# A change to a kernel

A Trainium2 kernel in Tile. Each change is traced through the code before it is run; then its result is given, and at the end why.

## The inputs

From the reference program:

~~~python
D_MODEL = 1024
BATCH = 1
SEQ = 256
DEPTH = 2
DEC_BATCH = 8
DEC_SEQ = 8
PAST_LEN = 1024
PAGE_SIZE = 128
MIX_W = D_MODEL
SSD_W = MIX_W // 2
SSD_HD = 64
SSD_H = SSD_W // SSD_HD
SSD_N = 128
SSD_G = 2
SSD_CONV = 4
SSD_CHUNK = 128
SSD_CONV_DIM = SSD_W + 2 * SSD_G * SSD_N
POOL_W = MIX_W // 4
POOL_WINDOWS = (2, 4, 8, 16)
POOL_GC = POOL_W // len(POOL_WINDOWS)
POOL_KEEP = max(POOL_WINDOWS) - 1
NSA_W = MIX_W // 4
NSA_HD = 64
NSA_H = NSA_W // NSA_HD
CMP_STRIDE = 16
CMP_LEN = 2 * CMP_STRIDE
CMP_HID = 2 * NSA_HD
SLC_BLOCK = 64
N_SELECT = 16
WINDOW = 512
Q_BLOCK = 128
ROPE_DIM = NSA_HD // 4
ROPE_THETA = 500000.0
D_FF = 4 * D_MODEL
FFN_CONV = 3
RMS_EPS = 1e-6
OFF_Z = SSD_W
OFF_XBC = OFF_Z + SSD_CONV_DIM
OFF_DT = OFF_XBC + SSD_H
OFF_POOL = OFF_DT + POOL_W
OFF_Q = OFF_POOL + NSA_W
OFF_KV = OFF_Q + 6 * NSA_HD
IN_W = OFF_KV + 3 * NSA_H
IN_SPLITS = (OFF_Z, OFF_XBC, OFF_DT, OFF_POOL, OFF_Q, OFF_KV)
kernel_name = 'hymba_ssd_pool_nsa_decode_step'
~~~

The reference program's inputs, by name, type and shape:

~~~text
x_prompt: float32 [1, 256, 1024]
x_sample: float32 [8, 8, 1024]
cache_nsa_kv: float32 [2, 80, 128, 4, 64]
page_table: int32 [8, 8]
state_nsa_win: float32 [2, 8, 512, 2, 64]
state_ssd_conv: float32 [2, 8, 3, 1024]
state_ssm: float32 [2, 8, 8, 64, 128]
state_pool: float32 [2, 8, 15, 256]
state_ffn_conv: float32 [2, 8, 2, 4096]
norm_mix_pre: float32 [2, 1024]
w_in: float32 [2, 1024, 2452]
ssd_conv_w: float32 [2, 4, 1024]
ssd_conv_b: float32 [2, 1024]
ssd_dt_bias: float32 [2, 8]
ssd_a_log: float32 [2, 8]
ssd_d: float32 [2, 8]
ssd_norm: float32 [2, 512]
pool_w: float32 [2, 4, 64, 64]
pool_scale: float32 [2, 256]
nsa_pe_k: float32 [2, 32, 64]
nsa_pe_v: float32 [2, 32, 64]
nsa_w1_k: float32 [2, 32, 64, 128]
nsa_w1_v: float32 [2, 32, 64, 128]
nsa_w2_k: float32 [2, 128, 64]
nsa_w2_v: float32 [2, 128, 64]
w_out: float32 [2, 1024, 1024]
norm_mix_post: float32 [2, 1024]
norm_ffn_pre: float32 [2, 1024]
ffn_w_gate: float32 [2, 1024, 4096]
ffn_w_val: float32 [2, 1024, 4096]
ffn_conv_w: float32 [2, 3, 4096]
ffn_conv_b: float32 [2, 4096]
ffn_w_down: float32 [2, 4096, 1024]
norm_ffn_post: float32 [2, 1024]
~~~

## The kernel

This version passes the check below. Parts that the changes do not touch are left out, as marked.

~~~python
import numpy as np
D, T, L = 1024, 320, 2
TOK = [(0, 128), (128, 128), (256, 64)]
NEG = -1.0e30
EPS = 1e-6
_o = 0
for _n, _w in (("ID", 128), ("ONE", 128), ("TRI", 128), ("TRIU", 128), ("TRIS", 64), ("TRIUS", 64), ("GM", 128), ("SEL", 256), ("REP", 192),
               ("CAU", 128), ("CMP", 32), ("HS", 12), ("NEW", 8), ("WOLD", 8), ("COS", 24), ("SIN", 24), ("RW", 2),
               ("IC", 32), ("J1", 14), ("BM", 4)):
    globals()["C_" + _n] = _o
    _o += _w
NCST = _o
V_MPRE, V_MPOST, V_FPRE, V_FPOST, V_CW, V_CB, V_SN, V_PS, V_FW, V_FB, V_D, V_DTB, V_AL = (
    0, 8, 16, 24, 32, 64, 72, 76, 78, 174, 206, 210, 218)
NV = 226
OUTS = {
    "o_y": (128, 8, 320), "o_rows": (2, 128, 3, 384), "o_winold": (2, 8, 504, 128),
    "o_conv": (2, 128, 8, 27), "o_ssp": (2, 128, 512), "o_sss": (2, 128, 8, 512),
    "o_pool": (2, 128, 2, 135), "o_ffn": (2, 128, 32, 18),
}
def constants():
    f = np.float32
# ... lines 23 to 61 left out
def prep(a):
    cc = np.ascontiguousarray
    A = {}
# ... lines 65 to 67 left out
    vec, wg, wd, wna, wnb, w1, w2, pw = [], [], [], [], [], [], [], []
# ... lines 69 to 79 left out
        def group(w):
            g.append(w.reshape(8, 128, 2, 128).transpose(2, 1, 0, 3).reshape(2, 128, 1024))
# ... lines 82 to 132 left out
    rs = rows[:, :64, 2].reshape(L, 8, 8, 6, 64)
# ... lines 134 to 143 left out
def build(ctx, tc, nc, A):
# ... lines 145 to 148 left out
    AF, OP = mybir.ActivationFunctionType, mybir.AluOpType
    X, XY = mybir.AxisListType.X, mybir.AxisListType.XY
    PE, DVE, ACT, POOL, SP = nc.tensor, nc.vector, nc.scalar, nc.gpsimd, nc.sync
    def pool(n, b, **k):
        return ctx.enter_context(tc.tile_pool(name=n, bufs=b, **k))
    one = pool("one", 1)
    raw_p = pool("raw", 3)
    wh_p = pool("wh", 3)
    wl_p = pool("wl", 2)
    xn_p = pool("xn", 1)
    w8_p = pool("w8", 6)
# ... lines 160 to 167 left out
    s2 = pool("s2", 2)
# ... lines 169 to 173 left out
    def n2(shape, name):
        return n2_p.tile(shape, F32, name=name, tag="n2")
    def d2(name):
        return d2_p.tile([128, 512], F32, name=name, tag="d2")
    def tmp(name):
        return tmp_p.tile([128, 455], F32, name=name, tag="tmp")
    def pairs(name, n=2):
        ts = [A_p.tile([128, 2, T], F32, name=name, tag="A") for _ in range(n)]
        return ts, [ts[i // 2][:, i % 2] for i in range(2 * n)]
    def n1(name):
        return n1_p.tile([128, 128], F32, name=name, tag="n1")
    def d1(name, dt=F32):
        return d1_p.tile([128, 256], dt, name=name, tag="d1")
    def io(name, n):
        return io_p.tile([128, 270], F32, name=name, tag="io")[:, :n]
    def nst(name):
        return ns.tile([128, 512], F32, name=name, tag="ns")
    def sdt(name):
        return sd.tile([128, 512], F32, name=name, tag="sd")
    xd = dram.tile([128, 8, T], F32, name="xd")
    def load_x(src):
        ts, x = pairs("x", 4)
        for i in range(4):
            SP.dma_start(ts[i], src[:, 2 * i:2 * i + 2])
        return x
    x = load_x(A["xT"])
    cst = one.tile([128, NCST], F32, name="cst")
    pt = one.tile([1, 64], I32, name="pt")
    ident = cst[:, C_ID:C_ID + 128]
    ones = cst[:, C_ONE:C_ONE + 128]
    def mm(out, l, r, start=True, stop=True):
        return PE.matmul(out, l, r, start=start, stop=stop, skip_group_check=True)
    def transpose(out, in_):
        k = in_.shape[0]
        return PE.transpose(out, in_, ident[:k, :k])
    def tt(eng, out, a, b, op):
        return eng.tensor_tensor(out, a, b, op)
    def samp(ap, w, o, n):
        return ap.rearrange("p (b w) -> p b w", w=w)[:, :, o:o + n]
    def b8(ap):
        return ap.rearrange("p (b q) -> p b q", q=8)
    def hp(a):
        return a.rearrange("p (h d) -> p h d", h=8)
    def rms(S, width):
        ps = sdt("ss")
        for j, (t0, n) in enumerate(TOK):
            mm(ps[:n, j:j + 1], S[:, t0:t0 + n], ones[:, 0:1])
        v = s2.tile([128, 3], F32, name="ms", tag="ms")
        POOL.memset(v, 1.0)
        DVE.tensor_scalar(v[:, 0:2], ps[:, 0:2], 1.0 / width, EPS, op0=OP.mult, op1=OP.add)
        DVE.tensor_scalar(v[:64, 2:3], ps[:64, 2:3], 1.0 / width, EPS, op0=OP.mult, op1=OP.add)
        y = s2.tile([128, 3], F32, name="rs", tag="rs")
        t = s2.tile([128, 3], F32, name="rt", tag="rt")
        DVE.tensor_scalar(y.bitcast(I32), v.bitcast(I32), -0.5, 1597463007.0, op0=OP.mult, op1=OP.add)
        for _ in range(3):
            tt(DVE, t, y, y, OP.mult)
            DVE.scalar_tensor_tensor(t, t, -0.5, v, op0=OP.mult, op1=OP.mult)
            DVE.scalar_tensor_tensor(y, t, 1.5, y, op0=OP.add, op1=OP.mult)
        pb = sdt("rb")
        for j, (t0, n) in enumerate(TOK):
            dg = tmp("dg")[:, :128]
            DVE.tensor_scalar(dg[:n, :n], ident[:n, :n], y[:n, j:j + 1], None, op0=OP.mult)
            mm(pb[:, t0:t0 + n], ones[:n, :], dg[:n, :n])
        rb = s2.tile([128, T], F32, name="rb", tag="rb")
        ACT.activation(rb, pb[:, :T], AF.Copy)
        return y, rb
    def split_into(h, lo, src):
        ACT.activation(h, src, AF.Copy)
        tt(DVE, lo, src, h.bitcast(F32), OP.subtract)
    def wsplit(src, width=1024):
        w = raw_p.tile([128, 1024], F32, name="raw", tag="raw")
        SP.dma_start(w[:, :width], src)
        h = wh_p.tile([128, 1024], F32R, name="wh", tag="wh")
        lo = wl_p.tile([128, 1024], F32R, name="wl", tag="wl")
        split_into(h[:, :width], lo[:, :width], w[:, :width])
        return h, lo
    def mtile(hl, xh, xl, step=128, off=0, slot=0):
        ps = (big, sd, ns)[slot].tile([128, 512], F32, name="mt", tag=("big", "sd", "ns")[slot])
        h, lo = hl
        n = len(xh)
        for k in range(n):
            s = slice(step * k + off, step * k + off + 128)
            mm(ps[:, :T], h[:, s], xh[k], start=k == 0, stop=False)
            mm(ps[:, :T], h[:, s], xl[k], start=False, stop=False)
            mm(ps[:, :T], lo[:, s], xh[k], start=False, stop=k == n - 1)
        return ps
    def sq_acc(S, src, first, eng):
        if first:
            ACT.activation(S, src, AF.Square)
        else:
            q = tmp("sq")[:, :T]
            ACT.activation(q, src, AF.Square)
            tt(eng, S, S, q, OP.add)
    def prenorm(x, wcol, vec, upd):
        xh = xn_p.tile([128, 8, T], F32R, name="xh", tag="xh")
        xl = xn_p.tile([128, 8, T], F32R, name="xl", tag="xl")
        S = s2.tile([128, T], F32, name="S", tag="S")
        for k in range(8):
            if upd is not None:
                upd(x, k)
            w = vec[:, wcol + k:wcol + k + 1]
            ACT.activation(xh[:, k], x[k], AF.Identity, scale=w)
            DVE.scalar_tensor_tensor(xl[:, k], x[k], w, xh[:, k].bitcast(F32), op0=OP.mult, op1=OP.subtract)
            sq_acc(S, x[k], k == 0, POOL if k % 2 else DVE)
        return [xh[:, k] for k in range(8)], [xl[:, k] for k in range(8)], S
    def updater(mixo, w, rb):
        def f(x, k):
            t = tmp("xt")[:, :T]
            DVE.scalar_tensor_tensor(t, mixo[k], w(k), rb, op0=OP.mult, op1=OP.mult)
            tt(POOL if k % 2 else DVE, x[k], x[k], t, OP.add)
        return f
    def gather(l, src, g):
        t = w8_p.tile([128, 16, 128], F32, name="cache", tag="w8")
        with tc.manual_schedule(engines={SP.engine}):
            for i in range(16):
                r = SP.value_load(pt[0:1, 16 * g + i:16 * g + i + 1], min_val=0, max_val=79)
                SP.dma_start(t[:, i], A[src][l, bass.ds(r, 1)].rearrange("o p c -> (o p) c"))
        return t
    def params(l):
        c = SimpleNamespace(l=l)
        c.vec = s2.tile([128, NV], F32, name="vec", tag="vec")
        SP.dma_start(c.vec, A["vec"][l])
        c.V = lambda i: c.vec[:, i:i + 1]
        return c
    def natural(c):
        l = c.l
        c.q2 = [A_p.tile([128, j, 256], F32, name="qn", tag="A") for j in (2, 1)]
        c.qn = [c.q2[0][:, 0], c.q2[0][:, 1], c.q2[1][:, 0]]
        c.gd = s1.tile([128, 3, 20], F32, name="gd", tag="gd")
        c.kvn = s1.tile([128, 3, 384], F32, name="kvn", tag="kvn")
        for t_ in (c.qn[2], c.gd[:, 2], c.kvn[:, 2]):
            POOL.memset(t_[64:128], 0.0)
        rn8 = s1.tile([128, 3], F32, name="rn8", tag="rn8")
        DVE.tensor_scalar(rn8, c.rn, 0.125, None, op0=OP.mult)
        for src, width in (("wna", 276), ("wnb", 384)):
            pss = [nst("nat") for _ in TOK]
            for k in range(8):
                if k % 2 == 0:
                    hh, ll = wsplit(A[src][l][:, k:k + 2].rearrange("p k c -> p (k c)"), 2 * width)
                s = slice((k % 2) * width, (k % 2) * width + width)
                for (t0, n), ps in zip(TOK, pss):
                    mm(ps[:n, :width], c.xh[k][:, t0:t0 + n], hh[:, s], start=k == 0, stop=False)
                    mm(ps[:n, :width], c.xl[k][:, t0:t0 + n], hh[:, s], start=False, stop=False)
                    mm(ps[:n, :width], c.xh[k][:, t0:t0 + n], ll[:, s], start=False, stop=k == 7)
            for j, ((t0, n), ps) in enumerate(zip(TOK, pss)):
                if src == "wna":
                    ACT.activation(c.qn[j][:n], ps[:n, :256], AF.Copy, scale=rn8[:n, j:j + 1])
                    DVE.tensor_scalar(c.gd[:n, j], ps[:n, 256:276], c.rn[:n, j:j + 1], None, op0=OP.mult)
                else:
                    ACT.activation(c.kvn[:n, j], ps[:n, :384], AF.Copy, scale=c.rn[:n, j:j + 1])
    def rope(t, j0, nj, heads, stride):
        co = cst[:, C_COS + 8 * j0:C_COS + 8 * (j0 + nj)].rearrange("p (j d) -> p j d", j=nj)
        si = cst[:, C_SIN + 8 * j0:C_SIN + 8 * (j0 + nj)].rearrange("p (j d) -> p j d", j=nj)
        v = t.rearrange("p j (h s) -> p j h s", s=stride)
# ... lines 328 to 337 left out
    def gates_dt(c):
        c.gt = gt = s1.tile([128, 3, 12], F32, name="gt", tag="gt")
        ACT.activation(gt, c.gd[:, :, 0:12], AF.Exp, scale=-1.0)
        DVE.tensor_scalar(gt, gt, 1.0, None, op0=OP.add)
        DVE.reciprocal(gt, gt)
        sh = [128, 3, 8]
        xd, e_, dn, s_, q_, dt, an = [s1.tile(sh, F32, name=n, tag=n) for n in ("xd", "e_", "dn", "s_", "q_", "dt", "an")]
# ... lines 345 to 348 left out
        DVE.tensor_scalar(dn, e_, 2.0, None, op0=OP.add)
# ... lines 350 to 355 left out
        DVE.scalar_tensor_tensor(dn, dn, 1.0, s_, op0=OP.add, op1=OP.mult)
        DVE.tensor_scalar(xd, xd, 0.0, None, op0=OP.max)
        DVE.scalar_tensor_tensor(dt, dn, 2.0, xd, op0=OP.mult, op1=OP.add)
        ea = s1.tile([128, 8], F32, name="ea", tag="ea")
        ACT.activation(ea, c.vec[:, V_AL:V_AL + 8], AF.Exp)
        DVE.scalar_tensor_tensor(an, dt, -1.0, ea[:, None, :].to_broadcast(sh), op0=OP.mult, op1=OP.mult)
        c.dt, c.an = dt, an
    def xbc(c):
        l, V = c.l, c.V
        _, c.xsT = pairs("xsT")
        _, c.BC = pairs("BC")
        scv = io("scv", 192).rearrange("p (m b k) -> p m b k", m=8, b=8)
        SP.dma_start(scv, A["s_conv"][l])
        ocv = io("ocv", 216).rearrange("p (m k) -> p m k", m=8)
        for m in range(8):
            ps = mtile(wsplit(A["wg"][l, m // 2, m % 2]), c.xh, c.xl)
            ext = tmp("ext")
            es = ext[:, 259:347]
            POOL.memset(ext[:, 0:3], 0.0)
            POOL.tensor_copy(samp(es, 11, 0, 3), scv[:, m])
            tt(DVE, ext[:, 3:259], ps[:, 0:256], c.rb[:, 0:256], OP.mult)
            tt(DVE, samp(es, 11, 3, 8), b8(ps[:, 256:T]), b8(c.rb[:, 256:T]), OP.mult)
            POOL.tensor_copy(ocv[:, m, 0:3], ext[:, 256:259])
            POOL.tensor_copy(ocv[:, m, 3:27].rearrange("p (b k) -> p b k", k=3), samp(es, 11, 8, 3))
            cv = tmp("cv")
            DVE.tensor_scalar(cv[:, 0:344], ext[:, 0:344], V(V_CW + 4 * m), None, op0=OP.mult)
            for k in range(1, 4):
                DVE.scalar_tensor_tensor(cv[:, 0:344], ext[:, k:k + 344], V(V_CW + 4 * m + k), cv[:, 0:344],
                                         op0=OP.mult, op1=OP.add)
            dst = c.xsT[m] if m < 4 else c.BC[m - 4]
            ACT.activation(dst[:, 0:256], cv[:, 0:256], AF.Silu, bias=V(V_CB + m))
            ACT.activation(b8(dst[:, 256:T]), samp(cv[:, 259:347], 11, 0, 8), AF.Silu, bias=V(V_CB + m))
        SP.dma_start(A["o_conv"][l], ocv)
    def zgate(c):
        _, c.sz = pairs("sz")
        for m in range(4):
            ps = mtile(wsplit(A["wg"][c.l, 4 + m // 2, m % 2]), c.xh, c.xl)
            tt(DVE, c.sz[m], ps[:, :T], c.rb, OP.mult)
            ACT.activation(c.sz[m], c.sz[m], AF.Silu)
    def pooling(c):
        l = c.l
        spl = io("spl", 240).rearrange("p (m b k) -> p m b k", m=2, b=8)
        SP.dma_start(spl, A["s_pool"][l])
        opl = io("opl", 270).rearrange("p (m k) -> p m k", m=2)
        ic = cst[:, C_IC:C_IC + 32].rearrange("p (m t) -> p m t", m=2)
        lo_, hi_ = slice(0, 64), slice(64, 128)
        c.pld = []
        for m in range(2):
            ps = mtile(wsplit(A["wg"][l, 6, m]), c.xh, c.xl)
            pex, ua, ub, pld = tmp("pex"), tmp("ua"), tmp("ub"), tmp("pld")
            es = pex[:, 271:455]
            POOL.memset(pex[:, 0:15], 0.0)
            POOL.tensor_copy(samp(es, 23, 0, 15), spl[:, m])
            tt(DVE, pex[:, 15:271], ps[:, 0:256], c.rb[:, 0:256], OP.mult)
            tt(DVE, samp(es, 23, 15, 8), b8(ps[:, 256:T]), b8(c.rb[:, 256:T]), OP.mult)
            POOL.tensor_copy(opl[:, m, 0:15], pex[:, 256:271])
            POOL.tensor_copy(opl[:, m, 15:135].rearrange("p (b k) -> p b k", k=15), samp(es, 23, 8, 15))
            tt(POOL, ua[:, 1:455], pex[:, 1:455], pex[:, 0:454], OP.add)
            if m == 0:
                tt(POOL, ub[hi_, 3:455], ua[hi_, 3:455], ua[hi_, 1:453], OP.add)
            else:
                tt(POOL, ub[:, 3:455], ua[:, 3:455], ua[:, 1:453], OP.add)
                tt(POOL, ua[:, 7:455], ub[:, 7:455], ub[:, 3:451], OP.add)
                tt(POOL, ub[hi_, 15:455], ua[hi_, 15:455], ua[hi_, 7:447], OP.add)
            tt(POOL, ua[lo_, 15:31], ua[lo_, 15:31], ic[lo_, m], OP.mult)
            tt(POOL, ub[hi_, 15:31], ub[hi_, 15:31], ic[hi_, m], OP.mult)
            for r, s in ((lo_, ua), (hi_, ub)):
                rw = cst[r, C_RW + m:C_RW + m + 1]
                DVE.scalar_tensor_tensor(pld[r, 0:256], s[r, 15:271], rw, pex[r, 15:271], op0=OP.mult, op1=OP.subtract)
                DVE.scalar_tensor_tensor(b8(pld[r, 256:T]), samp(s[r, 271:455], 23, 15, 8), rw,
                                         samp(pex[r, 271:455], 23, 15, 8), op0=OP.mult, op1=OP.subtract)
            c.pld.append(pld)
        SP.dma_start(A["o_pool"][l], opl)
    def pool_out(c):
        for m in range(2):
            ps = sdt("pl")
            mm(ps[:, :T], c.w2[:, 160 + 128 * m:288 + 128 * m], c.pld[m][:, :T])
            s = c.V(V_PS + m)
            ACT.activation(c.mh[:, 4 + m], ps[:, :T], AF.Copy, scale=s)
            DVE.scalar_tensor_tensor(c.ml[:, 4 + m], ps[:, :T], s, c.mh[:, 4 + m].bitcast(F32),
                                     op0=OP.mult, op1=OP.subtract)
    CH = [(0, 128, C_TRI, C_TRIU), (128, 128, C_TRI, C_TRIU), (256, 64, C_TRIS, C_TRIUS)]
    def ssd(c):
        l, V, an, dt, xsT, BC = c.l, c.V, c.an, c.dt, c.xsT, c.BC
        ps = sdt("ac")
        acn = s1.tile([128, 3, 16], F32, name="acn", tag="acn")
        POOL.memset(acn[64:128, 2], 0.0)
        for i, (t0, n, tri, triu) in enumerate(CH):
            mm(ps[:n, 16 * i:16 * i + 8], cst[:n, tri:tri + n], an[:n, i])
            mm(ps[:n, 16 * i + 8:16 * i + 16], cst[:n, triu:triu + n], an[:n, i])
        DVE.tensor_copy(acn[:, 0:2], ps[:, 0:32].rearrange("p (c k) -> p c k", c=2))
        DVE.tensor_copy(acn[:64, 2], ps[:64, 32:48])
        dte = s1.tile([128, 3, 8], F32, name="dte", tag="dte")
        ACT.activation(dte, acn[:, :, 8:16], AF.Exp)
        S0 = None
        for i, (t0, n, tri, triu) in enumerate(CH):
            ts = slice(t0, t0 + n)
            Gt = [A_p.tile([128, 4, 128], F32, name="G", tag="A") for _ in range(2)]
            Et = [A_p.tile([128, 4, 128], F32, name="E", tag="A") for _ in range(2)] if i else None
            El = s2.tile([128, 8, 8], F32, name="El", tag="El") if i else None
            for hh in range(2):
                pa = sdt("abc")
                for h in range(4):
                    lh = an[:n, i, 4 * hh + h:4 * hh + h + 1].to_broadcast([n, 128])
                    mm(pa[:, 128 * h:128 * h + n], lh, cst[:n, tri:tri + n])
                for h in range(4):
                    DVE.tensor_scalar(Gt[hh][:n, h, :n], pa[:n, 128 * h:128 * h + n],
                                      acn[:n, i, 4 * hh + h:4 * hh + h + 1], 0.0, op0=OP.subtract, op1=OP.min)
                if i:
                    ACT.activation(Et[hh][:, :, :n], pa.rearrange("p (h s) -> p h s", h=4)[:, :, :n], AF.Exp)
                    POOL.tensor_copy(El[:, 4 * hh:4 * hh + 4, 0:1] if i == 1 else El[:, 4 * hh:4 * hh + 4],
                                     Et[hh][:, :, 127:128] if i == 1 else Et[hh][:, :, 7:64:8])
                ACT.activation(Gt[hh][:n, :, :n], Gt[hh][:n, :, :n], AF.Exp)
            pc = sdt("cb")
            for g in range(2):
                mm(pc[:n, 128 * g:128 * g + n], BC[g][:, ts], BC[2 + g][:, ts])
# ... lines 472 to 480 left out
            xdt = A_p.tile([128, 512], F32, name="xdt", tag="A")
            xde = A_p.tile([128, 512], F32, name="xde", tag="A")
# ... lines 483 to 516 left out
            else:
# ... lines 518 to 521 left out
                for q in range(2):
# ... lines 523 to 525 left out
                    bs = A_p.tile([128, 256], F32R, name="bs", tag="A")
                    ACT.activation(bs[:96], pr[:96, 0:256], AF.Copy)
                    tt(DVE, bs[64:96], pr[64:96, 0:256], bs[64:96].bitcast(F32), OP.subtract)
                    pr = sdt("rx_")
                    mm(pr[:96], rep, xde[:64])
                    xs = A_p.tile([128, 512], F32R, name="xs", tag="A")
                    ACT.activation(xs[:96], pr[:96], AF.Copy)
                    tt(DVE, xs[32:64], pr[32:64], xs[32:64].bitcast(F32), OP.subtract)
                    h0 = []
                    ph = sdt("yoh")
                    for j in range(4):
                        h = d2("h0")
                        h0.append(h)
                        SP.dma_start(h, A["s_ssm"][l][:, 4 * q + j])
                        for g in range(2):
                            mm(ph[32 * j:32 * j + 32, 256 * g:256 * g + 256],
                               csp[:, g, 8 * (4 * q + j):8 * (4 * q + j) + 32], h[:, 256 * g:256 * g + 256])
                        bm = d1("bm", F32R)[:96]
                        DVE.tensor_scalar(bm, bs[:96].bitcast(F32), cst[:96, C_BM + j:C_BM + j + 1], None, op0=OP.mult)
                        pn = sdt("sn")
                        for g in range(2):
                            mm(pn[:, 256 * g:256 * g + 256], bm[:, 128 * g:128 * g + 128], xs[:96, 256 * g:256 * g + 256])
                        hn = d2("hn")
                        tt(POOL, hp(hn), hp(h), El[:, :, 4 * q + j:4 * q + j + 1].to_broadcast([128, 8, 64]), OP.mult)
                        tt(DVE, hn, hn, pn, OP.add)
                        SP.dma_start(A["o_sss"][l][:, 4 * q + j], hn)
                    yo = d2("yo")
                    ACT.activation(yo, ph, AF.Copy)
                    py = sdt("yot")
                    for m in range(4):
                        transpose(py[:, 128 * m:128 * m + 128], yo[:, 128 * m:128 * m + 128])
                    yof = d1("yof")[:, :128].rearrange("p (m t) -> p m t", m=4)
                    sl = slice(256 + 32 * q, 288 + 32 * q)
                    for hf in range(2):
                        r = slice(64 * hf, 64 * hf + 64)
                        for k in range(2):
                            pv = py[r, 256 * k:256 * k + 256].rearrange("p (m j i) -> p m j i", m=2, j=4)[:, :, :, 0:8]
                            ev = Et[k][r, hf::2, 32 * q:32 * q + 32]
                            tt(DVE, yof[r, 2 * k:2 * k + 2].rearrange("p m (j i) -> p m j i", i=8), pv,
                               ev.rearrange("p m (j i) -> p m j i", i=8), OP.mult)
                    for m in range(4):
                        tt(POOL, xsT[m][:, sl], xsT[m][:, sl], yof[:, m], OP.add)
    def ssd_norm(c):
        ys = c.xsT
        S = s2.tile([128, T], F32, name="S", tag="S")
        for m in range(4):
            tt(POOL, ys[m], ys[m], c.sz[m], OP.mult)
            sq_acc(S, ys[m], m == 0, DVE)
        _, rs = rms(S, 512)
        for m in range(4):
            DVE.scalar_tensor_tensor(ys[m], ys[m], c.V(V_SN + m), rs, op0=OP.mult, op1=OP.mult)
            split_into(c.mh[:, m], c.ml[:, m], ys[m])
    def load_w1(c):
        c.w2 = s1.tile([128, 416], F32, name="w2", tag="w2")
        SP.dma_start(c.w2, A["w2"][c.l])
        ck = s1.tile([128, 4, 80], F32, name="ckT", tag="ckT")
        c.ckT = [ck[0:64], ck[64:128]]
        c.cvb = [s1.tile([80, 4, 64], F32, name="cvb", tag=f"cvb{g}") for g in range(2)]
        c.w1 = []
        for kv in range(2):
            w = w8_p.tile([128, 16, 128], F32, name="w1", tag="w8")
            SP.dma_start(w, A["w1"][c.l, kv].rearrange("p (k c) -> p k c", k=16))
            c.w1.append(w)
    def enc_bias(c):
        c.hb = s1.tile([128, 2], F32, name="hb", tag="hb")
        ps = nst("hb")
        for kv in range(2):
            for kk in range(16):
                o = 128 + 16 * kv + kk
                mm(ps[:, kv:kv + 1], c.w1[kv][:, kk], c.w2[:, o:o + 1], start=kk == 0, stop=kk == 15)
        DVE.tensor_copy(c.hb, ps[:, 0:2])
    def compress(c, units, chs=None):
        l = c.l
        for gg in units:
            g, b0 = gg // 2, 2 * (gg % 2)
            ch = chs.pop(0) if chs else gather(l, "ccmp", gg)
            chv = ch.rearrange("p a c -> p (a c)").rearrange("p (b c s) -> p b c s", b=2, s=16)
            hT = n2([128, 512], "hT")[:, :320].rearrange("p (v b c) -> p v b c", v=2, b=2)
            POOL.memset(hT, 0.0)
            for kv in range(2):
                ps = nst("cs")
                pv = ps[:, 0:126].rearrange("p (b c) -> p b c", b=2)
                for kk in range(16):
                    hi, k8 = kk // 8, kk % 8
                    mm(pv, c.w1[kv][:, kk], chv[:, :, hi:hi + 63, 2 * k8 + kv], start=kk == 0, stop=kk == 15)
                ACT.activation(hT[:, kv, :, 8:71], pv, AF.Gelu_apprx_tanh, bias=c.hb[:, kv:kv + 1])
            ps = nst("cks")
            r = slice(64 * g, 64 * g + 64)
            mm(ps[r, 0:160], c.w2[:, 0:64], hT[:, 0].rearrange("p b c -> p (b c)"))
            ACT.activation(c.ckT[g][:, b0:b0 + 2].rearrange("p b c -> p (b c)"), ps[r, 0:160], AF.Copy)
            ps = nst("cvs")
            for b in range(2):
                mm(ps[:80, 64 * b:64 * b + 64], hT[:, 1, b], c.w2[:, 64:128])
            ACT.activation(c.cvb[g][:, b0:b0 + 2].rearrange("p b c -> p (b c)"), ps[:80, 0:128], AF.Copy)
    def nsa_prep(c):
        l, kvn, qn = c.l, c.kvn, c.qn
        pcl = n2([128, 2, 8, 16], "pcl")
        c.KT = KT = s1.tile([64, 528], F32, name="KT", tag="KT")
# ... lines 624 to 656 left out
        ps = nst("ckp")
        mm(ps[:64, 0:16], c.w2[:, 0:64], hc[:, 0, 0:16])
        DVE.tensor_copy(KT[:, 256:272], ps[:64, 0:16])
        ps = nst("cvp")
# ... lines 661 to 663 left out
        c.cvd = s1.tile([128, 4, 64], F32, name="cvd", tag="cvd")
# ... lines 665 to 668 left out
        c.qsT = s1.tile([128, 8, 4, 8], F32, name="qsT", tag="qsT")
        ps = nst("qsT")
# ... lines 671 to 674 left out
        c.nT = A_p.tile([128, 2, T], F32, name="nT", tag="A")
# ... lines 676 to 688 left out
    def prompt_scores(c, qt):
        nb = qt + 1
        Sx = w8_p.tile([128, 4, 512], F32, name="Sx", tag="w8")
# ... lines 692 to 707 left out
        nm = s2.tile([128, 3, 4], F32, name="nm", tag="nm")
        sx = s2.tile([128, 3, 4], F32, name="sx", tag="sx")
# ... lines 710 to 733 left out
    def prompt_out(c, qt):
        kvn, nb, Sx, Pc = c.kvn, qt + 1, c.Sx[qt], c.Pc[qt]
        ps = nst("pct")
# ... lines 737 to 739 left out
        with tc.manual_schedule(engines={PE.engine}):
# ... lines 741 to 744 left out
            for h in range(4):
# ... lines 746 to 749 left out
                PT = n2([128, 512], "PT")
# ... lines 751 to 760 left out
    def sample_load(c, g):
        c.ws[g] = [wv_p.tile([128, 4, 256], F32, name=n, tag=n) for n in ("wk", "wv")]
        for kv in range(2):
            SP.dma_start(c.ws[g][kv], A["wst"][c.l, kv][:, 4 * g:4 * g + 4])
        c.sl[g] = []
        for t in [gather(c.l, "cslc", 2 * g + i) for i in range(2)]:
            c.sl[g] += [t[:, 0:8], t[:, 8:16]]
    def sample_scores(c, g):
        l, qsT, ws, sl = c.l, c.qsT, c.ws[g], c.sl[g]
        Ps = c.Ps[g] = w8_p.tile([128, 1616], F32, name="Ps", tag="w8")
        pC, pD = nst("sC"), nst("sD")
        o = [slice(32 * b, 32 * b + 32) for b in range(4)]
        B = range(4)
# ... lines 774 to 780 left out
        nm = s2.tile([128, 3], F32, name="nms", tag="nms")
        sx = s2.tile([128, 3], F32, name="sxs", tag="sxs")
# ... lines 783 to 786 left out
        imp = s2.tile([128, 14], F32, name="imp", tag="imp")
# ... lines 788 to 792 left out
        mn = s2.tile([128, 2], F32, name="mn", tag="mn")
        sj = s2.tile([128, 16], F32, name="sj", tag="sj")
# ... lines 795 to 812 left out
        pg = nst("gs")
        mm(pg[:, 0:12], cst[:64, C_SEL + 128 * g:C_SEL + 128 * g + 128], c.gt[:64, 2])
        gs = s1.tile([128, 12], F32, name="gs", tag="gs")
        gr = s1.tile([128, 3], F32, name="gr", tag="gr")
# ... lines 817 to 826 left out
    def sample_out(c, g):
        Ps, ws, sl = c.Ps[g], c.ws[g], c.sl[g]
        o = [slice(32 * b, 32 * b + 32) for b in range(4)]
        B = range(4)
        srcs = [Ps[:, 128 * a:128 * a + 128] for a in range(8)] + [Ps[:, 1104 + 128 * k:1232 + 128 * k] for k in range(4)]
        srcs += [Ps[:, 1024:1104]]
        pO = nst("Os")
        for i0 in range(0, 13, 4):
            ps = nst("pTs")
            PT = n2([128, 4, 128], "PT")
            cnt = min(4, 13 - i0)
            rows = 128 if i0 < 12 else 80
            for i in range(cnt):
                transpose(ps[:rows, 128 * i:128 * i + 128], srcs[i0 + i])
            v = ps[:rows, 0:128 * cnt].rearrange("p (i r) -> p i r", r=128)
            if i0 % 8:
                ACT.activation(PT[:rows, 0:cnt], v, AF.Copy)
            else:
                DVE.tensor_copy(PT[:rows, 0:cnt], v)
            for i in range(i0, i0 + cnt):
                for b in B:
                    if 8 <= i < 12:
                        v, r = ws[1][:, b, 64 * (i - 8):64 * (i - 8) + 64], 128
                    elif i < 8:
                        v, r = sl[b][:, i, 64:128], 128
                    else:
                        v, r = c.cvb[g][:, b], 80
                    mm(pO[o[b], 0:64], PT[:r, i - i0, o[b]], v, start=i == 0, stop=i == 12)
        os_ = n1("os_").rearrange("p (a d) -> p a d", a=2)
        ACT.activation(os_, pO[:, None, 0:64].to_broadcast([128, 2, 64]), AF.Copy)
        ps = nst("oT")
        transpose(ps[:, 0:128], os_.rearrange("p a d -> p (a d)"))
        t0 = 256 + 32 * g
        for hf in range(2):
            r = slice(64 * hf, 64 * hf + 64)
            DVE.tensor_copy(c.nT[r, :, t0:t0 + 32].rearrange("p m (b q) -> p m b q", q=8),
                            ps[r, 0:128].rearrange("p (b h q) -> p h b q", b=4, h=4)[:, hf::2])
    def out_proj(c):
        mhk, mlk = [c.mh[:, k] for k in KO], [c.ml[:, k] for k in KO]
        _, mixo = pairs("mixo", 4)
        S = s2.tile([128, T], F32, name="S", tag="S")
        for m in range(8):
            ps = mtile(wsplit(A["wg"][c.l, 7 + m // 2, m % 2]), mhk, mlk)
            ACT.activation(mixo[m], ps[:, :T], AF.Copy)
            sq_acc(S, ps[:, :T], m == 0, DVE)
        _, rb = rms(S, D)
        return updater(mixo, lambda k: c.V(V_MPOST + k), rb)
    def ffn(c, x, upd):
        l, V = c.l, c.V
        xh, xl, S = prenorm(x, V_FPRE, c.vec, upd)
        _, rb = rms(S, D)
        _, fo = pairs("fo", 4)
        acts = []
        def gate_val(m, sff, off):
            pg = mtile(wsplit(A["wg"][l, 11 + m, 0]), xh, xl, slot=ROT[2 * m % 8])
            ext = tmp("fext")
            es = ext[:, 258:338]
            POOL.memset(ext[:, 0:2], 0.0)
            POOL.tensor_copy(samp(es, 10, 0, 2), sff[:, m % 8])
            tt(DVE, ext[:, 2:258], pg[:, 0:256], rb[:, 0:256], OP.mult)
            tt(DVE, samp(es, 10, 2, 8), b8(pg[:, 256:T]), b8(rb[:, 256:T]), OP.mult)
            POOL.tensor_copy(off[:, m % 8, 0:2], ext[:, 256:258])
            POOL.tensor_copy(off[:, m % 8, 2:18].rearrange("p (b k) -> p b k", k=2), samp(es, 10, 8, 2))
            cv = tmp("fc")
            ACT.activation(cv[:, 0:336], ext[:, 0:336], AF.Identity, scale=V(V_FW + 3 * m), bias=V(V_FB + m))
            for k in (1, 2):
                DVE.scalar_tensor_tensor(cv[:, 0:336], ext[:, k:k + 336], V(V_FW + 3 * m + k), cv[:, 0:336],
                                         op0=OP.mult, op1=OP.add)
            ACT.activation(cv[:, 0:336], cv[:, 0:336], AF.Gelu_apprx_tanh)
            pv = mtile(wsplit(A["wg"][l, 11 + m, 1]), xh, xl, slot=ROT[(2 * m + 1) % 8])
            a = tmp("fa")[:, :T]
            tt(DVE, a, pv[:, :T], rb, OP.mult)
            tt(POOL, a[:, 0:256], a[:, 0:256], cv[:, 0:256], OP.mult)
            tt(POOL, b8(a[:, 256:T]), b8(a[:, 256:T]), samp(cv[:, 258:338], 10, 0, 8), OP.mult)
            hl = A_p.tile([128, 2, T], F32R, name="act", tag="A")
            split_into(hl[:, 0], hl[:, 1], a)
            acts.append((hl[:, 0], hl[:, 1]))
        S2 = s2.tile([128, T], F32, name="S", tag="S")
        def down(q):
            ks = acts[4 * q:4 * q + 4]
            for mg in range(4):
                hl = wsplit(A["wd"][l, 4 * q + mg])
                for m in (2 * mg, 2 * mg + 1):
                    ps = mtile(hl, [a[0] for a in ks], [a[1] for a in ks], 256, 128 * (m % 2), ROT[m])
                    if q == 0:
                        ACT.activation(fo[m], ps[:, :T], AF.Copy)
                    else:
                        tt(DVE, fo[m], fo[m], ps[:, :T], OP.add)
                    if q == 7:
                        sq_acc(S2, fo[m], m == 0, DVE)
        for q in range(9):
            if q < 8:
                if q % 2 == 0:
                    sff = io("sff", 128).rearrange("p (m b k) -> p m b k", m=8, b=8)
                    SP.dma_start(sff, A["s_ffn"][l][:, 4 * q:4 * q + 8])
                    off = io("off", 144).rearrange("p (m k) -> p m k", m=8)
                for i in range(4):
                    gate_val(4 * q + i, sff, off)
                if q % 2:
                    SP.dma_start(A["o_ffn"][l][:, 4 * q - 4:4 * q + 4], off)
            if q:
                down(q - 1)
        _, rb = rms(S2, D)
        return updater(fo, lambda k: V(V_FPOST + k), rb)
    KO = (4, 5, 6, 7, 0, 1, 2, 3)
    ROT = (0, 1, 2, 0, 1, 2, 1, 2)
    upd = None
    c = params(0)
    for l in range(L):
        c.xh, c.xl, S = prenorm(x, V_MPRE, c.vec, upd)
        if l == 0:
            SP.dma_start(cst, A["cst"])
        else:
            for k in range(8):
                SP.dma_start(xd[:, k], x[k])
        c.rn, c.rb = rms(S, D)
        c.Sx, c.Pc, c.Ps, c.ws, c.sl = [], [], {}, {}, {}
        natural(c)
        rope(c.q2[0], 0, 2, 4, 64)
        rope(c.q2[1], 2, 1, 4, 64)
        rope(c.kvn, 0, 3, 3, 128)
        SP.dma_start(A["o_rows"][l], c.kvn)
        gates_dt(c)
        if l == 0:
            SP.dma_start(pt, A["pt"])
            load_w1(c)
            enc_bias(c)
# ... lines 954 to 968 left out
            sample_out(c, 1)
        else:
            nsa_prep(c)
            new_rows(c)
# ... lines 973 to 977 left out
            prompt_out(c, 1)
            sample_load(c, 1)
            sample_scores(c, 1)
            sample_out(c, 0)
            sample_out(c, 1)
            xbc(c)
        ssd(c)
        zgate(c)
        pooling(c)
        c.mh = xn_p.tile([128, 8, T], F32R, name="mh", tag="xh")
        c.ml = xn_p.tile([128, 8, T], F32R, name="ml", tag="xl")
        pool_out(c)
        for m in range(2):
            split_into(c.mh[:, 6 + m], c.ml[:, 6 + m], c.nT[:, m])
        ssd_norm(c)
        SP.dma_start(A["o_winold"][l], A["wnat"][l][:, 8:512])
        upd = out_proj(c)
        x = load_x(xd if l else A["xT"])
        if l + 1 < L:
            n = params(l + 1)
            load_w1(n)
            enc_bias(n)
            compress(n, (0, 1))
        upd = ffn(c, x, upd)
        if l + 1 < L:
            compress(n, (2, 3))
            c = n
    for k in range(8):
        upd(x, k)
        SP.dma_start(A["o_y"][:, k], x[k])
def kernel(**inputs):
    from contextlib import ExitStack
# ... lines 1010 to 1012 left out
    from concourse.bass_utils import run_bass_kernel_spmd
    nc = bacc.Bacc("TRN2", target_bir_lowering=False, num_devices=1)
    arrays = prep(inputs)
    A = {n: nc.dram_tensor(n, v.shape, mybir.dt.from_np(v.dtype), kind="ExternalInput").ap() for n, v in arrays.items()}
    A.update({n: nc.dram_tensor(n, s, mybir.dt.float32, kind="ExternalOutput").ap() for n, s in OUTS.items()})
# ... lines 1018 to 1020 left out
    r = run_bass_kernel_spmd(nc, [arrays], core_ids=[0])
    return post(r.results[0])
~~~

## The check

Each version is built for the chip and then run in the instruction-level simulator with its race detector on. The run must end, and the outputs must be finite and agree with the reference within bounds. A version can fail by a data race, a semaphore race, a deadlock, NaN or inf, wrong values, a read of memory that it has not written, or a refusal by the build. The simulator fills memory that was never written with NaN and refuses most reads of bytes that still belong to an earlier tile. Tile gives a tile its slot at its first write; tiles of one tag take their slots in the order in which the code first writes them, while other ready work may be reordered; a deadlock over slots is found when the kernel is built.

## Change 1, to the kernel above

~~~diff
--- before.py
+++ after.py
@@ -214,10 +214,14 @@
         return ap.rearrange("p (b q) -> p b q", q=8)
     def hp(a):
         return a.rearrange("p (h d) -> p h d", h=8)
+    def ssum(ps, S, first=True, last=True):
+        for j, (t0, n) in enumerate(TOK):
+            mm(ps[:n, j:j + 1], S[:, t0:t0 + n], ones[:, 0:1], start=first and j == 0, stop=last)
     def rms(S, width):
-        ps = sdt("ss")
-        for j, (t0, n) in enumerate(TOK):
-            mm(ps[:n, j:j + 1], S[:, t0:t0 + n], ones[:, 0:1])
+        ps = S
+        if S.shape[1] == T:
+            ps = sdt("ss")
+            ssum(ps, S)
         v = s2.tile([128, 3], F32, name="ms", tag="ms")
         POOL.memset(v, 1.0)
         DVE.tensor_scalar(v[:, 0:2], ps[:, 0:2], 1.0 / width, EPS, op0=OP.mult, op1=OP.add)
@@ -231,28 +235,30 @@
             DVE.scalar_tensor_tensor(y, t, 1.5, y, op0=OP.add, op1=OP.mult)
         pb = sdt("rb")
         for j, (t0, n) in enumerate(TOK):
-            dg = tmp("dg")[:, :128]
-            DVE.tensor_scalar(dg[:n, :n], ident[:n, :n], y[:n, j:j + 1], None, op0=OP.mult)
-            mm(pb[:, t0:t0 + n], ones[:n, :], dg[:n, :n])
+            mm(pb[:, t0:t0 + n], y[:n, j:j + 1].to_broadcast([n, 128]), ident[:n, :n])
         rb = s2.tile([128, T], F32, name="rb", tag="rb")
         ACT.activation(rb, pb[:, :T], AF.Copy)
         return y, rb
     def split_into(h, lo, src):
         ACT.activation(h, src, AF.Copy)
         tt(DVE, lo, src, h.bitcast(F32), OP.subtract)
-    def wsplit(src, width=1024):
+    def wsplit(src, width=1024, ahead=False):
         w = raw_p.tile([128, 1024], F32, name="raw", tag="raw")
         SP.dma_start(w[:, :width], src)
-        h = wh_p.tile([128, 1024], F32R, name="wh", tag="wh")
-        lo = wl_p.tile([128, 1024], F32R, name="wl", tag="wl")
+        if ahead:
+            t = w8_p.tile([128, 2, 1024], F32R, name="wa", tag="w8")
+            h, lo = t[:, 0], t[:, 1]
+        else:
+            h = wh_p.tile([128, 1024], F32R, name="wh", tag="wh")
+            lo = wl_p.tile([128, 1024], F32R, name="wl", tag="wl")
         split_into(h[:, :width], lo[:, :width], w[:, :width])
         return h, lo
-    def mtile(hl, xh, xl, step=128, off=0, slot=0):
+    def mtile(hl, xh, xl, step=128, off=0, slot=0, k0=0):
         ps = (big, sd, ns)[slot].tile([128, 512], F32, name="mt", tag=("big", "sd", "ns")[slot])
         h, lo = hl
         n = len(xh)
         for k in range(n):
-            s = slice(step * k + off, step * k + off + 128)
+            s = slice(step * (k0 + k) + off, step * (k0 + k) + off + 128)
             mm(ps[:, :T], h[:, s], xh[k], start=k == 0, stop=False)
             mm(ps[:, :T], h[:, s], xl[k], start=False, stop=False)
             mm(ps[:, :T], lo[:, s], xh[k], start=False, stop=k == n - 1)
@@ -267,20 +273,22 @@
     def prenorm(x, wcol, vec, upd):
         xh = xn_p.tile([128, 8, T], F32R, name="xh", tag="xh")
         xl = xn_p.tile([128, 8, T], F32R, name="xl", tag="xl")
-        S = s2.tile([128, T], F32, name="S", tag="S")
+        ps = sdt("ss")
         for k in range(8):
             if upd is not None:
                 upd(x, k)
             w = vec[:, wcol + k:wcol + k + 1]
             ACT.activation(xh[:, k], x[k], AF.Identity, scale=w)
             DVE.scalar_tensor_tensor(xl[:, k], x[k], w, xh[:, k].bitcast(F32), op0=OP.mult, op1=OP.subtract)
-            sq_acc(S, x[k], k == 0, POOL if k % 2 else DVE)
-        return [xh[:, k] for k in range(8)], [xl[:, k] for k in range(8)], S
+            q = tmp("sq")[:, :T]
+            ACT.activation(q, x[k], AF.Square)
+            ssum(ps, q, k == 0, k == 7)
+        return [xh[:, k] for k in range(8)], [xl[:, k] for k in range(8)], ps
     def updater(mixo, w, rb):
         def f(x, k):
             t = tmp("xt")[:, :T]
             DVE.scalar_tensor_tensor(t, mixo[k], w(k), rb, op0=OP.mult, op1=OP.mult)
-            tt(POOL if k % 2 else DVE, x[k], x[k], t, OP.add)
+            tt(POOL, x[k], x[k], t, OP.add)
         return f
     def gather(l, src, g):
         t = w8_p.tile([128, 16, 128], F32, name="cache", tag="w8")
@@ -399,10 +407,10 @@
         opl = io("opl", 270).rearrange("p (m k) -> p m k", m=2)
         ic = cst[:, C_IC:C_IC + 32].rearrange("p (m t) -> p m t", m=2)
         lo_, hi_ = slice(0, 64), slice(64, 128)
-        c.pld = []
+        _, c.pld = pairs("pld", 1)
         for m in range(2):
             ps = mtile(wsplit(A["wg"][l, 6, m]), c.xh, c.xl)
-            pex, ua, ub, pld = tmp("pex"), tmp("ua"), tmp("ub"), tmp("pld")
+            pex, ua, ub, pld = tmp("pex"), tmp("ua"), tmp("ub"), c.pld[m]
             es = pex[:, 271:455]
             POOL.memset(pex[:, 0:15], 0.0)
             POOL.tensor_copy(samp(es, 23, 0, 15), spl[:, m])
@@ -424,12 +432,11 @@
                 DVE.scalar_tensor_tensor(pld[r, 0:256], s[r, 15:271], rw, pex[r, 15:271], op0=OP.mult, op1=OP.subtract)
                 DVE.scalar_tensor_tensor(b8(pld[r, 256:T]), samp(s[r, 271:455], 23, 15, 8), rw,
                                          samp(pex[r, 271:455], 23, 15, 8), op0=OP.mult, op1=OP.subtract)
-            c.pld.append(pld)
         SP.dma_start(A["o_pool"][l], opl)
     def pool_out(c):
         for m in range(2):
             ps = sdt("pl")
-            mm(ps[:, :T], c.w2[:, 160 + 128 * m:288 + 128 * m], c.pld[m][:, :T])
+            mm(ps[:, :T], c.w2[:, 160 + 128 * m:288 + 128 * m], c.pld[m])
             s = c.V(V_PS + m)
             ACT.activation(c.mh[:, 4 + m], ps[:, :T], AF.Copy, scale=s)
             DVE.scalar_tensor_tensor(c.ml[:, 4 + m], ps[:, :T], s, c.mh[:, 4 + m].bitcast(F32),
@@ -564,17 +571,17 @@
                             tt(DVE, yof[r, 2 * k:2 * k + 2].rearrange("p m (j i) -> p m j i", i=8), pv,
                                ev.rearrange("p m (j i) -> p m j i", i=8), OP.mult)
                     for m in range(4):
-                        tt(POOL, xsT[m][:, sl], xsT[m][:, sl], yof[:, m], OP.add)
+                        tt(DVE, xsT[m][:, sl], xsT[m][:, sl], yof[:, m], OP.add)
     def ssd_norm(c):
         ys = c.xsT
         S = s2.tile([128, T], F32, name="S", tag="S")
         for m in range(4):
-            tt(POOL, ys[m], ys[m], c.sz[m], OP.mult)
+            tt(DVE, ys[m], ys[m], c.sz[m], OP.mult)
+            w = c.V(V_SN + m)
+            ACT.activation(c.mh[:, m], ys[m], AF.Identity, scale=w)
+            DVE.scalar_tensor_tensor(c.ml[:, m], ys[m], w, c.mh[:, m].bitcast(F32), op0=OP.mult, op1=OP.subtract)
             sq_acc(S, ys[m], m == 0, DVE)
-        _, rs = rms(S, 512)
-        for m in range(4):
-            DVE.scalar_tensor_tensor(ys[m], ys[m], c.V(V_SN + m), rs, op0=OP.mult, op1=OP.mult)
-            split_into(c.mh[:, m], c.ml[:, m], ys[m])
+        return rms(S, 512)[1]
     def load_w1(c):
         c.w2 = s1.tile([128, 416], F32, name="w2", tag="w2")
         SP.dma_start(c.w2, A["w2"][c.l])
@@ -861,14 +868,17 @@
             r = slice(64 * hf, 64 * hf + 64)
             DVE.tensor_copy(c.nT[r, :, t0:t0 + 32].rearrange("p m (b q) -> p m b q", q=8),
                             ps[r, 0:128].rearrange("p (b h q) -> p h b q", b=4, h=4)[:, hf::2])
-    def out_proj(c):
-        mhk, mlk = [c.mh[:, k] for k in KO], [c.ml[:, k] for k in KO]
+    def out_proj(c, rs):
+        hk, lk = [c.mh[:, k] for k in KO], [c.ml[:, k] for k in KO]
         _, mixo = pairs("mixo", 4)
         S = s2.tile([128, T], F32, name="S", tag="S")
         for m in range(8):
-            ps = mtile(wsplit(A["wg"][c.l, 7 + m // 2, m % 2]), mhk, mlk)
-            ACT.activation(mixo[m], ps[:, :T], AF.Copy)
-            sq_acc(S, ps[:, :T], m == 0, DVE)
+            hl = wsplit(A["wg"][c.l, 7 + m // 2, m % 2])
+            pn = mtile(hl, hk[:4], lk[:4], slot=2 - m % 2)
+            pd = mtile(hl, hk[4:], lk[4:], slot=1 + m % 2, k0=4)
+            tt(DVE, mixo[m], pd[:, :T], rs, OP.mult)
+            tt(DVE, mixo[m], mixo[m], pn[:, :T], OP.add)
+            sq_acc(S, mixo[m], m == 0, DVE)
         _, rb = rms(S, D)
         return updater(mixo, lambda k: c.V(V_MPOST + k), rb)
     def ffn(c, x, upd):
@@ -878,7 +888,7 @@
         _, fo = pairs("fo", 4)
         acts = []
         def gate_val(m, sff, off):
-            pg = mtile(wsplit(A["wg"][l, 11 + m, 0]), xh, xl, slot=ROT[2 * m % 8])
+            pg = mtile(wsplit(A["wg"][l, 11 + m, 0], ahead=m == 1), xh, xl, slot=ROT[2 * m % 8])
             ext = tmp("fext")
             es = ext[:, 258:338]
             POOL.memset(ext[:, 0:2], 0.0)
@@ -893,7 +903,7 @@
                 DVE.scalar_tensor_tensor(cv[:, 0:336], ext[:, k:k + 336], V(V_FW + 3 * m + k), cv[:, 0:336],
                                          op0=OP.mult, op1=OP.add)
             ACT.activation(cv[:, 0:336], cv[:, 0:336], AF.Gelu_apprx_tanh)
-            pv = mtile(wsplit(A["wg"][l, 11 + m, 1]), xh, xl, slot=ROT[(2 * m + 1) % 8])
+            pv = mtile(wsplit(A["wg"][l, 11 + m, 1], ahead=m == 1), xh, xl, slot=ROT[(2 * m + 1) % 8])
             a = tmp("fa")[:, :T]
             tt(DVE, a, pv[:, :T], rb, OP.mult)
             tt(POOL, a[:, 0:256], a[:, 0:256], cv[:, 0:256], OP.mult)
@@ -916,6 +926,7 @@
                         sq_acc(S2, fo[m], m == 0, DVE)
         for q in range(9):
             if q < 8:
+                SP.dma_start(A["o_winold"][l, q], A["wnat"][l, q, 8:512])
                 if q % 2 == 0:
                     sff = io("sff", 128).rearrange("p (m b k) -> p m b k", m=8, b=8)
                     SP.dma_start(sff, A["s_ffn"][l][:, 4 * q:4 * q + 8])
@@ -932,10 +943,11 @@
     ROT = (0, 1, 2, 0, 1, 2, 1, 2)
     upd = None
     c = params(0)
+    SP.dma_start(cst[:, 0:256], A["cst"][:, 0:256])
     for l in range(L):
         c.xh, c.xl, S = prenorm(x, V_MPRE, c.vec, upd)
         if l == 0:
-            SP.dma_start(cst, A["cst"])
+            SP.dma_start(cst[:, 256:], A["cst"][:, 256:])
         else:
             for k in range(8):
                 SP.dma_start(xd[:, k], x[k])
@@ -981,17 +993,16 @@
             sample_out(c, 0)
             sample_out(c, 1)
             xbc(c)
+        pooling(c)
         ssd(c)
         zgate(c)
-        pooling(c)
         c.mh = xn_p.tile([128, 8, T], F32R, name="mh", tag="xh")
         c.ml = xn_p.tile([128, 8, T], F32R, name="ml", tag="xl")
         pool_out(c)
         for m in range(2):
             split_into(c.mh[:, 6 + m], c.ml[:, 6 + m], c.nT[:, m])
-        ssd_norm(c)
-        SP.dma_start(A["o_winold"][l], A["wnat"][l][:, 8:512])
-        upd = out_proj(c)
+        rs = ssd_norm(c)
+        upd = out_proj(c, rs)
         x = load_x(xd if l else A["xT"])
         if l + 1 < L:
             n = params(l + 1)
~~~

### Trace

1. Hunks in order.
   - `ssum` is new: three one-column fp32 matmuls, with `start=first and j == 0`. `rms` takes either an SBUF `S` or a ready PSUM `sd` tile.
   - `rms` replaces the diagonal tile with `y[...].to_broadcast([n, 128])` as lhsT and `ident` as rhs; one `tmp` tile per token block goes.
   - `wsplit(ahead=)` takes one `w8` tile for h and lo. `mtile(k0=)` shifts the weight slice.
   - `prenorm` accumulates squares in one `sd` bank; `updater` adds on POOL.
   - `pooling` and `pool_out`: `c.pld` becomes one tag `A` tile.
   - The last ssd add and the ssd_norm product move to DVE. ssd_norm splits unnormalised values and returns `rs`.
   - `out_proj` uses two half products in `ns` and `sd`.
   - `ffn`: `ahead=m == 1`, and eight `o_winold` DMAs.
   - `cst` is loaded in two parts. `pooling` moves before `ssd`.

2. `ssum` in `prenorm`: can the single start flag lose a sum? At k=0, j=0 writes `ps[:128, 0:1]` with start. By the Trainium skill's PSUM page this clears the bits of the whole 2 KiB bank on the quadrants written, here all four. Then j=1 writes column 1 without start: its bit is clear, so it overwrites and sets it. j=2 writes 64 partitions of column 2, also clear, and overwrites. At k=1 all three have `start=False` with bits set and add; k=4 does likewise; k=7 adds with `stop=True`. No later start touches this bank until the tile is released. A start on j=1 would be harmless only for a one-shot sum; none is issued here. All three matmuls of a k depend on the same `q`, and PE runs matmuls in program order. Sums are right.

3. Is every read of `ps` in `rms` of written bytes? `ps[:, 0:2]` is written by j=0,1 over 128 partitions, `ps[:64, 2:3]` by j=2. `v[64:, 2]` comes from the memset of 1.0. The test `S.shape[1] == T` gives 320 for the `s2` tile and 512 for the `sd` tile, so the branch falls correctly for ssd_norm, out_proj and S2 (SBUF) and for both prenorm results (PSUM). The DVE ops take one PSUM tensor each.

4. Are `ones` present at the first `prenorm`? `C_ID` is 0 and `C_ONE` is 128, each 128 wide. `SP.dma_start(cst[:, 0:256], ...)` stands before the loop, so columns 128:256 are written before `ones[:, 0:1]` is read, and `ident` too. The rest, `cst[:, 256:]`, is loaded after the first prenorm, ahead of rope and the other users in code order. Tile orders a reader of each part after its DMA.

5. Broadcast in `rms`: out[m, t] = sum over p of y[p]·ident[p, t] = y[t], equal on all 128 rows. The lhsT is [n,128], the rhs [n,n], the output `pb[:, t0:t0+n]`. For j=2, n=64. Each matmul starts and clears bits, but the data stay and nothing accumulates afterwards. A step-0 fp32 lhsT is also the form of `lh` in `ssd`.

6. `ahead`: bytes and slots. [128,2,1024] F32R is 8192 B per partition, equal to the [128,16,128] fp32 w8 tile, so no growth. Six slots; in layer 0's ffn the order of first writes is w1, w1, cache, cache (compress 0,1), wa, wa, cache, cache (compress 2,3). w1 stays live into layer 1; the first caches end in compress without need of ffn. Live at the wa writes: at most 2+2+2 = 6. The later caches wait for the first caches or wa, which are freed by matmuls earlier in the code. Layer 1 has no load of w1 for a next layer. Earlier Ps, Sx and slice caches end with the attention code. No cycle. `h[:, :width]`, its bitcast and `h[:, s]` are valid on `t[:, 0]`.

7. `pld` in tag `A`: might slots run out? `pairs("pld", 1)` gives one tile and two [128,320] views, written whole: partitions 0:64 and 64:128, columns 0:256 and 256:320. It is live from pooling through ssd and zgate to pool_out. The A count is in a left-out line. A bound comes from ffn: x takes 4, acts 0..7 are first written before `down(0)`, and fo takes 4 in down(0) while acts 0..3 are still read; so about 15 or 16 slots exist. In ssd the printed live tiles are xsT 2, BC 2, nT 1, pld 1, then G 2, E 2, xdt, xde, bs, xs: 14. x is reloaded later and holds none. The left-out ssd lines may add A tiles; parts of `ssd` are unseen, so this stays a residual doubt rather than a finding.

8. `pooling` before `ssd`: it reads `c.xh`, `c.xl`, `c.rb`, `cst`, none of which ssd writes. The two `tmp` tiles formerly held to pool_out disappear. `c.mh` on tag xh still waits for zgate's last read of `c.xh`, earlier in code.

9. out_proj algebra. Formerly weight chunk k met `mh[KO[k]]`. Now `hk[:4]` is mh 4..7 with chunks 0..3, and `hk[4:]` is mh 0..3 with `k0=4`, slices 512 to 1024. mh 0..3 hold ys·w without the token factor; `pd * rs + pn` restores it, since rs depends on the token column only. `S` in ssd_norm is summed after the product with sz and without w, as before.

10. out_proj resources. m=0: pn in ns, pd in sd; m=1: pn in sd, pd in ns; m=7 as m=1. Each add names one PSUM operand and one SBUF operand. Tiles are released by DVE reads earlier than the next need, so even one slot per pool makes progress. `rs` is in tag rb with two slots: at out_proj c.rb is finished, so the slots hold rs and out_proj's rb. ffn's rb takes rs's slot, whose last reader is the m=7 multiply. No cycle.

11. `o_winold`: q = 0..7 writes `[l, q]`, shape [504,128], from `wnat[l, q, 8:512]`; q = 8 is skipped by `if q < 8`. All eight batches are covered once. They overwrite no other output.

12. Engine moves: POOL adds x and t, both SBUF; DVE adds xsT and yof, both starting at partition 0. F32R outputs of ACT and DVE in ssd_norm have the shapes used in prenorm, and mh 0..3 are written before `mtile` reads them.

13. Weighing. No printed line leads to a fault. The riskiest new access is the shared-bank accumulation of `ssum`, closed by `start=first and j == 0` covering all four quadrants first. What remains is the unseen A count in ssd, which would show as a slot deadlock. The forecast is a pass.

Verdict before the run: it passes the check (chance of passing: 84 in 100).

### Result

The version passed the check.

## Why change 1 passed

A near version read memory that it had not written, or went out of bounds:

~~~text
RuntimeError: Attempt to read data for sbuf tensor cst_123 (id: 10) accessed memory that's uninitialized
~~~

From that version to this one:

~~~diff
--- before.py
+++ after.py
@@ -217,5 +217,5 @@
     def ssum(ps, S, first=True, last=True):
         for j, (t0, n) in enumerate(TOK):
-            mm(ps[:n, j:j + 1], S[:, t0:t0 + n], ones[:, 0:1], start=first, stop=last)
+            mm(ps[:n, j:j + 1], S[:, t0:t0 + n], ones[:, 0:1], start=first and j == 0, stop=last)
     def rms(S, width):
         ps = S
@@ -944,8 +944,9 @@
     upd = None
     c = params(0)
+    SP.dma_start(cst[:, 0:256], A["cst"][:, 0:256])
     for l in range(L):
         c.xh, c.xl, S = prenorm(x, V_MPRE, c.vec, upd)
         if l == 0:
-            SP.dma_start(cst, A["cst"])
+            SP.dma_start(cst[:, 256:], A["cst"][:, 256:])
         else:
             for k in range(8):
~~~

The easiest place to break was the first `prenorm`. Before this change it read nothing of `cst`; `ones` was first read later, in `rms`, after `SP.dma_start(cst, A["cst"])`. Now `ssum(ps, q, k == 0, k == 7)` inside `prenorm` reads `ones[:, 0:1]`, which is column 128 of `cst`. Tile takes dependencies from code order, so a load written after the call cannot feed that read.

The line `SP.dma_start(cst[:, 0:256], A["cst"][:, 0:256])` before the loop writes columns 0 to 255, which hold `C_ID` and `C_ONE`. The near version kept the whole load after `prenorm`, and its message names exactly this: a read of uninitialized `cst_123`.

The other differing line is `start=first and j == 0`. In the near version `start=first` held for j = 0, 1 and 2 at k = 0. By the Trainium skill's PSUM page a `first_mm` clears the bits of the whole bank on the written quadrants, so j = 1 and j = 2 would clear column 0's bits, and its k = 1 write would replace the k = 0 sum. That run stopped earlier, so this second fault is not run. Here one start on all four quadrants comes first, and columns 1 and 2 overwrite on clear bits.

On a chip. No chip run of this version is shown, and a pass in the simulator leaves that open.

The trace in hindsight. The forecast was right. Steps 2 and 4 decided it: the single start and the early load of columns 0 to 255. The run settles the open doubt of step 7 over tag `A`, which rested on left-out lines of `ssd`: the build found no deadlock. Step 6 too rested on unseen users of `w8`.

The count of 14 in step 7 is right for the printed lines, and x holds no slot in `ssd`, since its last reader there comes before and it is reloaded after. Its "so about 15 or 16 slots exist" does not follow: `ffn` can give at most a lower bound, and the size of the pool is in a left-out line.

To carry over. When a reduction moves into an earlier function, check that every constant it reads is loaded before that call in code order, and that, where the sums of several columns are open at once in one PSUM bank and quadrant, no matmul after the first one issued there has a start.
